# A change to a kernel

A Trainium2 kernel in Tile. Each change is traced through the code before it is run; then its result is given, and at the end why.

## The inputs

From the reference program:

~~~python
D_MODEL = 2048
BATCH = 1
SEQ = 256
DEPTH = 1
DEC_BATCH = 8
DEC_SEQ = 16
PAST_LEN = 512
CHUNK = 64
Q_BLOCK = 128
EPS = 1e-6
MLA_HEADS = 8
Q_LORA = 512
KV_LORA = 512
NOPE_DIM = 128
ROPE_DIM = 64
V_DIM = 128
ROPE_THETA = 10000.0
MLA_SCALE = (NOPE_DIM + ROPE_DIM) ** -0.5
GLA_HEADS = 4
GLA_DK = 128
GLA_DV = 256
GATE_RANK = 16
GATE_TAU = 16.0
MLA_WIDTH = MLA_HEADS * V_DIM
GLA_WIDTH = GLA_HEADS * GLA_DV
MIX_WIDTH = MLA_WIDTH + GLA_WIDTH
IN_SPLITS = (Q_LORA, KV_LORA, ROPE_DIM, GLA_HEADS * GLA_DK, GLA_HEADS * GLA_DK, GLA_WIDTH, GATE_RANK, GLA_WIDTH)
D_IN = Q_LORA + KV_LORA + ROPE_DIM + 2 * GLA_HEADS * GLA_DK + GLA_WIDTH + GATE_RANK + GLA_WIDTH
D_FF = -(-8 * D_MODEL // (3 * 256)) * 256
PLE_DIM = 256
kernel_name = "hybrid_mla_gla_streaming_step"
_drawn_inputs = setup_inputs
def setup_inputs(seed: int = 0) -> dict:
    key = jax.random.key(seed)
    ks = jax.random.split(key, 32)
    def nrm(k, shape, scale):
        return jax.random.normal(k, shape, jnp.float32) * scale
    def gain(k, n):
        return 1.0 + 0.05 * jax.random.normal(k, (DEPTH, n), jnp.float32)
    return {
        "x_prompt": nrm(ks[0], (BATCH, SEQ, D_MODEL), 1.0),
        "x_sample": nrm(ks[1], (DEC_BATCH, DEC_SEQ, D_MODEL), 1.0),
        "cache_ckv": nrm(ks[2], (DEPTH, DEC_BATCH, PAST_LEN, KV_LORA), 1.0),
        "cache_krope": nrm(ks[3], (DEPTH, DEC_BATCH, PAST_LEN, ROPE_DIM), 1.0),
        "state_gla": nrm(ks[4], (DEPTH, DEC_BATCH, GLA_HEADS, GLA_DK, GLA_DV), 2.0),
        "p_prompt": nrm(ks[5], (DEPTH, BATCH, SEQ, PLE_DIM), 1.0),
        "p_sample": nrm(ks[6], (DEPTH, DEC_BATCH, DEC_SEQ, PLE_DIM), 1.0),
        "g_pre_mix": gain(ks[7], D_MODEL),
        "w_in": nrm(ks[8], (DEPTH, D_MODEL, D_IN), D_MODEL ** -0.5),
        "g_q": gain(ks[9], Q_LORA),
        "w_uq": nrm(ks[10], (DEPTH, Q_LORA, MLA_HEADS * (NOPE_DIM + ROPE_DIM)), Q_LORA ** -0.5),
        "w_uk": nrm(ks[11], (DEPTH, KV_LORA, MLA_HEADS, NOPE_DIM), KV_LORA ** -0.5),
        "g_kv": gain(ks[12], KV_LORA),
        "w_ga": nrm(ks[13], (DEPTH, GATE_RANK, GLA_HEADS * GLA_DK), GATE_RANK ** -0.5),
        "b_ga": nrm(ks[14], (DEPTH, GLA_HEADS * GLA_DK), 0.1),
        "w_uv": nrm(ks[15], (DEPTH, KV_LORA, MLA_HEADS, V_DIM), KV_LORA ** -0.5),
        "g_gla": gain(ks[16], GLA_DV),
        "w_out": nrm(ks[17], (DEPTH, MIX_WIDTH, D_MODEL), MIX_WIDTH ** -0.5),
        "g_post_mix": gain(ks[18], D_MODEL),
        "g_pre_ffn": gain(ks[19], D_MODEL),
        "w_gate": nrm(ks[20], (DEPTH, D_MODEL, D_FF), D_MODEL ** -0.5),
        "w_up": nrm(ks[21], (DEPTH, D_MODEL, D_FF), D_MODEL ** -0.5),
        "w_down": nrm(ks[22], (DEPTH, D_FF, D_MODEL), D_FF ** -0.5),
        "g_post_ffn": gain(ks[23], D_MODEL),
        "w_ple": nrm(ks[24], (DEPTH, PLE_DIM, D_MODEL), PLE_DIM ** -0.5),
        "w_ple_gate": nrm(ks[25], (DEPTH, D_MODEL, D_MODEL), D_MODEL ** -0.5),
    }
def setup_inputs(seed=0):
    import zlib
    import numpy as np
    out = dict(_drawn_inputs(seed))
    spreads = {}
    factors = {'g_q': 6.184}
    for name, (base, spread) in spreads.items():
        noise = np.random.default_rng([zlib.crc32(name.encode()), seed]).standard_normal(out[name].shape)
        drawn = base * np.exp(spread * noise) if base else spread * noise
        out[name] = __import__('jax').numpy.asarray(drawn.astype(out[name].dtype))
    for name, factor in factors.items():
        out[name] = (out[name] * factor).astype(out[name].dtype)
    return out
~~~

## The kernel

This version passes the check below. Parts that the changes do not touch are left out, as marked.

~~~python
from contextlib import ExitStack
import numpy as np
import concourse.bass as bass
import concourse.tile as tile
from concourse import mybir
from concourse._compat import with_exitstack
F32 = mybir.dt.float32
F32R = mybir.dt.float32r
AF = mybir.ActivationFunctionType
ALU = mybir.AluOpType
AX = mybir.AxisListType
P = 128
DM = 2048
TP = 256
NB = 8
LB = 16
TS = NB * LB
T = TP + TS
NK = DM // P
PAST = 512
EPS = 1e-6
CKV = 512
NOPE = 128
ROPE = 64
NH = 8
GH = 4
DV = 256
# ... lines 28 to 31 left out
QG_SCALE = float(128 ** -0.5)
LEVELS = ((64, 32, 16, 8, 4, 2, 1), (64, 32, 16, 8, 4, 2, 1), (8, 4, 2, 1))
LV = (64, 32, 16, 8, 4, 2, 1)
# ... lines 35 to 40 left out
NCST = C_DSW + P
D_UP, D_US, D_LV = 0, P, 2 * P
D_PAR = D_LV + 64 * len(LV)
NDST = D_PAR + 2
G_PRE, G_POST, G_FPRE, G_FPOST, G_Q, G_KV, G_GLA = 0, 16, 32, 48, 64, 68, 72
NG = 74
@with_exitstack
def layer(ctx: ExitStack, tc: tile.TileContext, I, O):
    nc = tc.nc
    pe, dve, act, pool, sp = nc.tensor, nc.vector, nc.scalar, nc.gpsimd, nc.sync
    const = ctx.enter_context(tc.tile_pool(name="const", bufs=1))
    stream = ctx.enter_context(tc.tile_pool(name="stream", bufs=3))
    acts = ctx.enter_context(tc.tile_pool(name="acts", bufs=1))
    psum = ctx.enter_context(tc.tile_pool(name="psum", bufs=4, space=bass.MemoryType.PSUM))
    def bank(name, tag="g"):
        return psum.tile([P, 512], F32, name=name, tag=tag)
    def load(src, cols, parts=P):
        raw = stream.tile([P, 2048], F32, name="raw", tag="raw")
        sp.dma_start(out=raw[:parts, :cols], in_=src)
        return raw
    def split(raw, cols, step=1024):
        out = []
        for c in range(0, cols, step):
            n = min(step, cols - c)
            h = stream.tile([P, 1024], F32R, name="wh", tag="wh")
            l = stream.tile([P, 1024], F32R, name="wl", tag="wl")
            act.copy(out=h[:, :n], in_=raw[:, c:c + n])
            dve.tensor_tensor(out=l[:, :n], in0=raw[:, c:c + n], in1=h.bitcast(F32)[:, :n], op=ALU.subtract)
            out.append((h, l))
        return out
    def weights(src, cols=2048, step=1024):
        with tc.high_priority(offset=PRIO):
            return split(load(src, cols), cols, step)
    def mm3(out, w, a, start, stop):
        pe.matmul(out, lhsT=w[0], rhs=a[0], start=start, stop=False)
        pe.matmul(out, lhsT=w[0], rhs=a[1], start=False, stop=False)
# ... lines 77 to 90 stand in the diff
    epst = const.tile([P, 3], F32, name="epst")
    dve.memset(epst[:, 0:1], EPS)
    dve.memset(epst[:, 1:2], 1.0)
    dve.memset(epst[:, 2:3], float(np.log(SCALE)))
    def g(col, n=0):
        return gains[:, col + n:col + n + 1]
    def rstd(out, total, n, logscale=False):
        act.activation(out=out, in_=total, func=AF.Ln, scale=1.0 / n, bias=epst[:, 0:1])
        if logscale:
# ... lines 100 to 131 stand in the diff
            if c == 3:
                order = [(k, n) for n in range(4) for k in range(4)]
            for k, n in order:
# ... lines 135 to 141 stand in the diff
    mla = mla_stack.enter_context(tc.tile_pool(name="mla", bufs=1))
    cst = mla.tile([P, NCST], F32, name="cst")
    ckv = mla.tile([P, 4, T], F32, name="ckv")
    cqn = mla.tile([P, 4, T], F32, name="cqn")
    krd = mla.tile([P, T], F32, name="krd")
    gla_stack = ExitStack()
    gla = gla_stack.enter_context(tc.tile_pool(name="gla", bufs=1))
    def tmp(pl, shape=(P, 512), bufs=6):
# ... lines 150 to 197 stand in the diff
    def win_tile(name, m=P):
        if m == P:
            subs = weights(I["win"][next(win)])
            ps = bank(name)
            gemm(ps[:, :T], subs, a, NK)
        else:
            subs = weights(I["wmisc"], NK * m, 8 * m)
# ... lines 205 to 216 stand in the diff
    dve.memset(glr[64:96], 1.0)
# ... lines 218 to 224 stand in the diff
    rstd(rxt, pr[:, 0:3], DM)
    for c in range(3):
        pz = bank("pz", "s")
        pe.matmul(pz, lhsT=glr[64:81, c * P:(c + 1) * P], rhs=wga[64:81], start=True, stop=True)
        e = tmp(gla)
        act.activation(out=e, in_=pz, func=AF.Abs)
        act.activation(out=e, in_=e, func=AF.Exp, scale=-1.0)
        act.activation(out=e, in_=e, func=AF.Ln, bias=epst[:, 1:2])
        la = tmp(gla)
        dve.scalar_tensor_tensor(out=la, in0=pz, scalar=0.0, in1=e, op0=ALU.min, op1=ALU.subtract)
        pb = bank("pb", "s")
# ... lines 236 to 248 stand in the diff
            nb = 512 // (2 * m)
            d = tmp(gla)
            d3 = d.rearrange("p (x s) -> p x s", s=2 * m)
            b3 = b2.rearrange("p (x s) -> p x s", s=2 * m)
            dve.tensor_tensor(out=d3, in0=b3, in1=b3[:, :, m - 1:m].broadcast_to([P, nb, 2 * m]), op=ALU.subtract)
            act.activation(out=d3[:, :, :m], in_=d3[:, :, :m], func=AF.Exp, scale=-1.0)
            act.activation(out=d3[:, :, m:], in_=d3[:, :, m:], func=AF.Exp)
            ke = tmp(gla)
            dve.tensor_tensor(out=ke, in0=k2, in1=d, op=ALU.mult)
            qe = tmp(gla)
            dve.tensor_tensor(out=qe[:, :256].rearrange("p (x s) -> p x s", s=m),
                              in0=q2.rearrange("p (x s) -> p x s", s=2 * m)[:, :, m:], in1=d3[:, :, m:], op=ALU.mult)
            pl = bank("pl", "s")
            for h in range(GH):
                pe.matmul(pl[:, h * 64:(h + 1) * 64], lhsT=ke[:, h * P:(h + 1) * P], rhs=qe[:, h * 64:(h + 1) * 64],
                          start=True, stop=True)
            lm = dst[:, D_LV + 64 * LV.index(m):D_LV + 64 * LV.index(m) + 64]
            mk = tmp(gla)
            dve.tensor_tensor(out=mk[:, :256].rearrange("p (h t) -> p h t", h=GH),
                              in0=pl[:, :256].rearrange("p (h t) -> p h t", h=GH),
                              in1=lm.unsqueeze(1).broadcast_to([P, GH, 64]), op=ALU.mult)
            a3 = att.rearrange("p h (x s) -> p (h x) s", s=2 * m)[:, :, m:]
            dve.tensor_tensor(out=a3, in0=a3, in1=mk[:, :256].rearrange("p (x s) -> p x s", s=m), op=ALU.add)
    for half in range(2):
        banks = [bank("v") for _ in range(3)]
        for q in range(4):
            subs = weights(I["wvg"][4 * half + q])
            order = [(k, c) for k in range(4) for c in range(3)]
            if q == 3:
# ... lines 278 to 284 stand in the diff
                pe.matmul(banks[c], lhsT=al, rhs=wh, start=False, stop=last)
        for c in range(3):
            act.activation(out=vt[:, c, half * 512:(half + 1) * 512], in_=banks[c], func=AF.Copy, scale=rxt[:, c:c + 1])
    for j in range(8):
        ps = win_tile("r")
        oj = og[:, j // 2, j % 2]
        dve.tensor_tensor(out=oj, in0=ps[:, :T], in1=rx, op=ALU.mult)
        z = ev()
        act.activation(out=z, in_=oj, func=AF.Exp, scale=-1.0)
# ... lines 294 to 315 stand in the diff
        s = [tmp(gla) for _ in range(2)]
        for v in range(2):
            act.activation(out=s[v], in_=po[v], func=AF.Square)
        dve.tensor_tensor(out=s[0], in0=s[0], in1=s[1], op=ALU.add)
        ro = tmp(gla)
        rstd(ro, col_sums(s[0], 512, "so"), DV)
        r3 = ro.rearrange("p (h t) -> p h t", h=GH)
        for v in range(2):
            ov = og[:, :, v, sl]
            pool.tensor_tensor(out=ov, in0=ov, in1=r3, op=ALU.mult)
            dve.scalar_tensor_tensor(out=ov, in0=po[v].rearrange("p (h t) -> p h t", h=GH), scalar=g(G_GLA, v), in1=ov,
                                     op0=ALU.mult, op1=ALU.mult)
    eb = gla.tile([P, GH], F32, name="eb")
# ... lines 329 to 335 stand in the diff
                o = po[v][:, h * P:(h + 1) * P]
                col = h * DV + v * P
                pe.matmul(o, lhsT=vt[:, c, col:col + P], rhs=at_[c][:, h, :], start=True, stop=c == 0)
# ... lines 339 to 345 stand in the diff
            pst = bank("pst", "s")
            for h in (2 * i, 2 * i + 1):
                pe.matmul(pst[:, (h % 2) * DV:(h % 2 + 1) * DV], lhsT=kd[:, h * P:(h + 1) * P],
                          rhs=vt[:, c, h * DV:(h + 1) * DV], start=True, stop=True)
            if c == 0:
                act.copy(out=s1[:, 2 * i:2 * i + 2], in_=pst.rearrange("p (h v) -> p h v", h=2))
            else:
                for h in (2 * i, 2 * i + 1):
                    dve.scalar_tensor_tensor(out=s1[:, h], in0=s1[:, h], scalar=eb[:, h:h + 1],
# ... lines 355 to 386 stand in the diff
                                         in1=pst[:, e * DV:(e + 1) * DV], op0=ALU.mult, op1=ALU.add)
            pool.dma_start(out=O["gla_s"][2 * b2:2 * b2 + 2, h].rearrange("b d v -> d b v"), in_=s0)
    outputs(2, po)
    def norm4(name, z, gcol, logscale):
        ss = ev()
        for n in range(4):
            ps = win_tile(name)
            dve.tensor_tensor(out=z[:, n], in0=ps[:, :T], in1=rx, op=ALU.mult)
            if n == 0:
                act.activation(out=ss, in_=z[:, n], func=AF.Square)
            else:
                sq = ev()
                act.activation(out=sq[:, :T], in_=z[:, n], func=AF.Square)
                dve.tensor_tensor(out=ss, in0=ss, in1=sq[:, :T], op=ALU.add)
        rstd(ss, col_sums(ss, T, name + "p"), 512, logscale)
        for n in range(4):
            dve.scalar_tensor_tensor(out=z[:, n], in0=z[:, n], scalar=g(gcol, n), in1=ss, op0=ALU.mult, op1=ALU.mult)
    norm4("ckv", ckv, G_KV, False)
    pool.dma_start(out=O["ckvT"].rearrange("(n p) t -> p n t", p=P), in_=ckv)
    norm4("cq", cqn, G_Q, True)
    cos, sin = cst[:, C_COS:C_COS + T], cst[:, C_SIN:C_SIN + T]
    pdup, psw = bank("pdup", "s"), bank("psw", "s")
    pe.matmul(pdup[:, :T], lhsT=cst[0:64, C_DUP:C_DUP + P], rhs=kr, start=True, stop=True)
    pe.matmul(psw[:, :T], lhsT=cst[0:64, C_DSW:C_DSW + P], rhs=kr, start=True, stop=True)
    kt2 = tmp(gla)
    dve.tensor_tensor(out=krd, in0=pdup[:, :T], in1=cos, op=ALU.mult)
# ... lines 413 to 442 stand in the diff
    act.copy(out=ckn, in_=pt)
    dve.memset(qrs, 0.0)
    for cch in range(3):
        for s, w in enumerate(weights(I["wuq"][cch])):
            for n in range(2):
                nt = 4 * cch + 2 * s + n
# ... lines 449 to 467 stand in the diff
                    rows = slice(64 * e, 64 * e + 64)
                    dve.tensor_tensor(out=qrs[rows, :, 2 * j + e, :],
                                      in0=q1[rows, TP:T].rearrange("p (b t) -> p b t", t=LB),
                                      in1=q2[rows, TP:T].rearrange("p (b t) -> p b t", t=LB), op=ALU.add)
    smask = cst[:, C_SM:C_SM + 3 * P]
    for hp in range(4):
        if hp % 2 == 0:
            wk = weights(I["wuk"][hp // 2])
            wv = weights(I["wuv"][hp // 2])
        kw, vw = wk[hp % 2], wv[hp % 2]
        kn = att_p.tile([P, 2, TP], F32, name="kn", tag="kn", bufs=2)
        pkn = bank("pkn")
        for n in range(2):
            for k in range(4):
                col = (4 * n + k) * P
                mm3(pkn[:, n * TP:(n + 1) * TP], at(kw, slice(None), slice(col, col + P)), (ckh[:, k], ckl[:, k]),
                    k == 0, k == 3)
        act.copy(out=kn, in_=pkn.rearrange("p (n t) -> p n t", n=2))
# ... lines 486 to 498 left out
        for n in range(2):
            h = 2 * hp + n
            rows = slice(64 * n, 64 * n + 64)
# ... lines 502 to 507 left out
        for i, (sv, n) in enumerate(views):
            dve.tensor_reduce(out=st[:, 0, i], in_=sv, op=ALU.max, axis=AX.X, negate=True)
            for n in range(2):
                act.activation(out=sv[:, n], in_=sv[:, n], func=AF.Exp, bias=st[:, 0, i, n:n + 1],
                               accum_out=st[:, 1, i, n:n + 1])
        dve.reciprocal(out=st[:, 1], in_=st[:, 1])
        for i, (sv, n) in enumerate(views):
            dve.tensor_tensor(out=sv, in0=sv, in1=st[:, 1, i].unsqueeze(2).broadcast_to([P, 2, n]), op=ALU.mult)
        pT = att_p.tile([P, 2, 3, P], F32, name="pT", tag="pT", bufs=2)
        for n in range(2):
            ptr = bank("ptr", "s")
            for j in range(3):
                pe.transpose(out=ptr[:, j * P:(j + 1) * P], in_=s[:, n, j * P:(j + 1) * P], identity=ident)
            act.copy(out=pT[:, n], in_=ptr[:, :3 * P].rearrange("p (j q) -> p j q", j=3))
        po = bank("po", "s")
        for n in range(2):
            vn = slice(n * P, (n + 1) * P)
            o = po[:, n * TP:n * TP + P]
            pe.matmul(o, lhsT=vp[:, 0, vn], rhs=pT[:, n, 0], start=True, stop=True)
# ... lines 527 to 533 stand in the diff
    for cch in range(2):
        with tc.high_priority(offset=PRIO):
            w = load(I["wukT"][cch], 2048)
        for n in range(4):
            h = 4 * cch + n
            ps = bank("pql")
            for j in range(4):
                pe.matmul(ps[:, j * P:(j + 1) * P], lhsT=w[:, (4 * n + j) * P:(4 * n + j + 1) * P], rhs=qns[:, h],
                          start=True, stop=True)
            for j in range(4):
                (act.copy if j % 2 else dve.tensor_copy)(
                    out=ql[:, j, :, h, :], in_=ps[:, j * P:(j + 1) * P].rearrange("p (b t) -> p b t", b=NB))
# ... lines 546 to 552 stand in the diff
        with tc.high_priority(offset=PRIO // 4):
            pool.dma_start(out=keys[:, 0:4, :PAST], in_=I["ckT"][b])
            pool.dma_start(out=keys[:, 4, :PAST], in_=I["crT"][b])
            sp.dma_start(out=vals, in_=I["ck"][b])
        new = slice(TP + b * LB, TP + (b + 1) * LB)
        pool.tensor_copy(out=keys[:, 0:4, PAST:], in_=ckv[:, :, new])
        pool.tensor_copy(out=keys[:, 4, PAST:], in_=krd[:, new])
        sc = []
        for i in range(2):
            ps = bank("psc")
            for j in range(5):
                q = ql[:, j, b] if j < 4 else qrs[:, b]
                pe.matmul(ps[:, :HK], lhsT=q.rearrange("p h t -> p (h t)"), rhs=keys[:, j, i * HK:(i + 1) * HK],
                          start=j == 0, stop=j == 4)
            sc.append(ps)
# ... lines 568 to 573 left out
        for n, (dst, src) in enumerate(((p[:, :HK], sc[0][:, :HK]), (p[:, HK:PAST], sc[1][:, :PAST - HK]),
                                        (p[:, PAST + b * LB:PAST + (b + 1) * LB], sc[1][:, PAST - HK:HK]))):
            act.activation(out=dst, in_=src, func=AF.Exp, bias=st[:, 2:3], accum_out=st[:, 3 + n:4 + n])
        dve.tensor_reduce(out=st[:, 6:7], in_=st[:, 3:6], op=ALU.add, axis=AX.X)
        dve.reciprocal(out=st[:, 6:7], in_=st[:, 6:7])
# ... lines 579 to 585 left out
        act.copy(out=pT[:, 4], in_=ptn[:, :P])
        po = bank("pol", "s")
        for j in range(4):
            o = po[:, j * P:(j + 1) * P]
            for k in range(4):
                pe.matmul(o, lhsT=vals[:, k, j * P:(j + 1) * P], rhs=pT[:, k], start=k == 0, stop=False)
            pe.matmul(o, lhsT=ckn[:, j * P:(j + 1) * P], rhs=pT[:, 4], start=False, stop=True)
        for j in range(4):
            (act.copy if j % 2 else dve.tensor_copy)(
                out=ol[:, j, :, b, :], in_=po[:, j * P:(j + 1) * P].rearrange("p (h t) -> p h t", h=NH))
    for cch in range(2):
        with tc.high_priority(offset=PRIO):
            w = load(I["wuv"][cch], 2048)
        ps = bank("puv")
        for n in range(4):
# ... lines 601 to 607 stand in the diff
    ffn = ctx.enter_context(tc.tile_pool(name="ffn", bufs=1, reuse_waits="tile"))
# ... lines 609 to 621 stand in the diff
        gemm(ps, weights(I["wout"][n]), mix, NK)
        act.copy(out=acc[:, n], in_=ps)
        sq_add(sm, acc[:, n], n == 0)
# ... lines 625 to 631 stand in the diff
    def embedding(c):
        pT = load(I["pT"], 2 * T)[:, :2 * T].rearrange("p (k t) -> p k t", k=2)
        hl = []
        for k in range(2):
            h = ffn.tile([P, T], F32R, name="ph", tag="sh", bufs=10)
            l = ffn.tile([P, T], F32R, name="pl", tag="sl", bufs=10)
            act.copy(out=h, in_=pT[:, k])
            dve.tensor_tensor(out=l, in0=pT[:, k], in1=h.bitcast(F32), op=ALU.subtract)
            hl.append((h, l))
        for s, w in enumerate(weights(I["wple"][c])):
            for n in range(4):
                ps = bank("ple")[:, :T]
                for k in range(2):
                    col = (2 * n + k) * P
                    mm3(ps, at(w, slice(None), slice(col, col + P)), hl[k], k == 0, k == 1)
                if c == 0:
                    e = ffn.tile([P, T], F32, name="emb", tag="emb", bufs=8)
                else:
# ... lines 650 to 669 stand in the diff
        act.activation(out=z, in_=z, func=AF.Silu)
        y = tmp(ffn, (P, T), 6)
        dve.tensor_tensor(out=y, in0=pu, in1=rf, op=ALU.mult)
        dve.tensor_tensor(out=z, in0=z, in1=y, op=ALU.mult)
        h = ffn.tile([P, T], F32R, name="sh", tag="sh", bufs=10)
        l = ffn.tile([P, T], F32R, name="sl", tag="sl", bufs=10)
        act.copy(out=h, in_=z)
        dve.tensor_tensor(out=l, in0=z, in1=h.bitcast(F32), op=ALU.subtract)
        return h, l
    def gate_up(j):
        if j < 2:
            return gated(first[j], first[2 + j])
        ps = []
        for i in range(2):
            pb = bank("gu")[:, :T]
# ... lines 685 to 687 left out
    sd = ffn.tile([P, T], F32, name="sd", tag="sm", bufs=2)
# ... lines 689 to 692 left out
    for gi, gn in enumerate(FGROUPS):
        while len(ready) < gn + (1 if todo and len(todo) > 0 else 0) and todo:
            ready.append(gate_up(todo.pop(0)))
        for n in range(NK):
            if n % 2 == 0:
                per = gn * P
                subs = weights(I[f"wd{gi}"][n // 2], 2 * per, per)
            ps = bank("dn")[:, :T]
            w = subs[n % 2]
            for k in range(gn):
                mm3(ps, at(w, slice(None), slice(k * P, (k + 1) * P)), ready[k], k == 0, k == gn - 1)
            if gi == 0:
                act.copy(out=acc[:, n], in_=ps)
            else:
                dve.tensor_tensor(out=acc[:, n], in0=acc[:, n], in1=ps, op=ALU.add)
# ... lines 708 to 718 stand in the diff
            ps = first[n]
        else:
            ps = bank("pg")[:, :T]
            gemm(ps, weights(I["wpg"][n - 4]), h2, NK)
        z = tmp(ffn, (P, T), 6)
        act.activation(out=z, in_=ps, func=AF.Sigmoid)
        dve.tensor_tensor(out=z, in0=z, in1=emb[n], op=ALU.mult)
        dve.tensor_tensor(out=z, in0=z, in1=hh[:, n], op=ALU.add)
        pool.dma_start(out=O["yT"][n * P:(n + 1) * P, :], in_=z)
def _by_out(w):
    k, n = w.shape
    return np.ascontiguousarray(w.reshape(k // P, P, n // P, P).transpose(2, 1, 0, 3)).reshape(n // P, P, k)
def _by_k(w):
    return np.ascontiguousarray(w.reshape(4, 4, P, 512).transpose(0, 2, 1, 3)).reshape(4, P, 2048)
# ... lines 733 to 736 left out
def _constants():
# ... lines 738 to 740 left out
    for base, rows in ((C_SW, P), (C_DSW, 64)):
# ... lines 742 to 760 left out
    for x, m in enumerate(LV):
        col = np.arange(64)
# ... lines 763 to 766 left out
def kernel(**inputs):
# ... lines 768 to 775 left out
    cq, ckv, kr, qg, kg, vg, glr, rg = (w[:, i:j] for i, j in zip(cut[:-1], cut[1:]))
# ... lines 777 to 812 left out
    at = 0
# ... lines 814 to 818 left out
    feeds, I, O = {}, {}, {}
    for name, v in arrays.items():
        v = np.ascontiguousarray(v)
        feeds[f"in_{name}"] = v
        I[name] = nc.dram_tensor(f"in_{name}", v.shape, mybir.dt.from_np(v.dtype), kind="ExternalInput").ap()
    for name, shape in outs.items():
        O[name] = nc.dram_tensor(f"out_{name}", shape, F32, kind="ExternalOutput").ap()
# ... lines 826 to 839 left out
~~~

## The check

Each version is built for the chip and then run in the instruction-level simulator with its race detector on. The run must end, and the outputs must be finite and agree with the reference within bounds. A version can fail by a data race, a semaphore race, a deadlock, NaN or inf, wrong values, a read of memory that it has not written, or a refusal by the build. The simulator fills memory that was never written with NaN and refuses most reads of bytes that still belong to an earlier tile. Tile gives a tile its slot at its first write; tiles of one tag take their slots in the order in which the code first writes them, while other ready work may be reordered; a deadlock over slots is found when the kernel is built. The race detector takes semaphore waits and drains, with what follows from them, as order. Queue order serves between TensorE's matmuls and transposes, except in the row-tile case below; on another engine it does not order a compute instruction's write after an earlier compute instruction's read, whatever the distance. It also counts as data races, when nothing orders them, two engines on one PSUM bank and 32-partition quadrant, reads included; two matmuls from different row tiles of one tiling mode into one bank and quadrant; and two Pool instructions in which different Q7 cores both read or both write the same 16 partitions, the cores being counted from each operand's start partition. A wait on an engine's compute instruction covers its earlier compute instructions. Most reads of SBUF or PSUM bytes last written under another tensor's name are refused, padding included.

## Change 1, to the kernel above

~~~diff
--- before.py
+++ after.py
@@ -77,14 +77,19 @@
         pe.matmul(out, lhsT=w[1], rhs=a[0], start=False, stop=stop)
     def at(hl, *idx):
         return hl[0][idx], hl[1][idx]
-    def to_hl(hl, idx, src):
-        h, l = at(hl, *idx)
+    def to_hl(hl, src):
+        h, l = hl
         act.copy(out=h, in_=src)
         dve.tensor_tensor(out=l, in0=src, in1=h.bitcast(F32), op=ALU.subtract)
+    def scaled_hl(hl, src, gain):
+        h, l = hl
+        act.activation(out=h, in_=src, func=AF.Copy, scale=gain)
+        dve.scalar_tensor_tensor(out=l, in0=src, scalar=gain, in1=h.bitcast(F32), op0=ALU.mult, op1=ALU.subtract)
     PRIO = 3000
     act.preload_act_table_set("natural_log_exp_and_others")
     gains = const.tile([P, NG], F32, name="gains")
-    sp.dma_start(out=gains, in_=I["gains"])
+    with tc.high_priority(offset=2 * PRIO):
+        sp.dma_start(out=gains, in_=I["gains"])
     base = const.tile([P, 2 * P], F32, name="base")
     ident = base[:, :P]
     ones = base[:, P:]
@@ -100,32 +105,40 @@
             act.activation(out=out, in_=out, func=AF.Exp, scale=-0.5, bias=epst[:, 2:3])
         else:
             act.activation(out=out, in_=out, func=AF.Exp, scale=-0.5)
-    def rsqrt(out, total, n):
-        act.activation(out=out, in_=total, func=AF.Sqrt, scale=1.0 / n, bias=epst[:, 0:1])
-        dve.reciprocal(out=out, in_=out)
     def col_sums(src, width, name):
         ps = bank(name, "s")
         pe.matmul(ps[:, :width], lhsT=ones, rhs=src, start=True, stop=True)
         return ps[:, :width]
-    def act_pair(name):
-        h = acts.tile([P, NK, T], F32R, name=name + "h", tag="ah")
-        l = acts.tile([P, NK, T], F32R, name=name + "l", tag="al")
-        return h, l
+    class Pair:
+        def __init__(self, name):
+            self.parts = [[acts.tile([P, 8, T], F32R, name=f"{name}{x}{i}", tag=f"a{x}{i}") for i in range(2)] for x in "hl"]
+        def __call__(self, k, t=slice(None)):
+            if isinstance(k, slice):
+                i, k = k.start // 8, slice(k.start % 8, k.stop - 8 * (k.start // 8))
+            else:
+                i, k = k // 8, k % 8
+            return self.parts[0][i][:, k, t], self.parts[1][i][:, k, t]
     def gemm(out, subs, a, nk, m=P, per=8):
         for k in range(nk):
             w = subs[k // per]
             c = (k % per) * m
-            mm3(out, at(w, slice(None), slice(c, c + m)), at(a, slice(None), k), k == 0, k == nk - 1)
+            mm3(out, at(w, slice(None), slice(c, c + m)), a(k), k == 0, k == nk - 1)
     def gemm_group(srcs, a, name, before=None):
         banks = [bank(f"{name}{n}") for n in range(4)]
         for c in range(4):
-            if before:
-                before(c)
             if c == 0:
                 subs = []
+                raw = stream.tile([P, 2048], F32, name="raw", tag="raw")
                 for k in range(4):
-                    subs += weights(srcs[c][:, k * 512:(k + 1) * 512], 512)
+                    if before:
+                        before(k)
+                    with tc.high_priority(offset=PRIO):
+                        piece = raw[:, k * 512:(k + 1) * 512]
+                        sp.dma_start(out=piece, in_=srcs[0][:, k * 512:(k + 1) * 512])
+                        subs += split(piece, 512)
             else:
+                if before:
+                    before(4 * c, 4)
                 subs = weights(srcs[c])
             per = 1 if c == 0 else 2
             order = [(k, n) for k in range(4) for n in range(4)]
@@ -135,7 +148,7 @@
                 w = subs[k // per]
                 col = (k % per) * 512 + n * P
                 kk = 4 * c + k
-                mm3(banks[n][:, :T], at(w, slice(None), slice(col, col + P)), at(a, slice(None), kk),
+                mm3(banks[n][:, :T], at(w, slice(None), slice(col, col + P)), a(kk),
                     kk == 0, kk == NK - 1)
         return [b[:, :T] for b in banks]
     mla_stack = ExitStack()
@@ -150,48 +163,41 @@
         return pl.tile(list(shape), F32, name="tmp", tag="tmp", bufs=bufs)
     def ev():
         return gla.tile([P, T], F32, name="ev", tag="ev", bufs=3)
-    a = act_pair("a")
-    dst = gla.tile([P, NDST], F32, name="dst")
+    a = Pair("a")
     ssx = gla.tile([P, T], F32, name="ssx")
     wga = gla.tile([P, 512], F32, name="wga")
-    qg = gla.tile([P, 3, GH, P], F32, name="qg")
-    kg = gla.tile([P, 3, GH, P], F32, name="kg")
-    bc = gla.tile([P, 3, GH, P], F32, name="bc")
-    at_ = [gla.tile([P, GH, P], F32, name=f"att{c}") for c in range(3)]
     rxt = gla.tile([P, 3], F32, name="rxt")
     rx = gla.tile([P, T], F32, name="rx")
     glr = gla.tile([P, T], F32, name="glr")
+    dst = gla.tile([P, NDST], F32, name="dst")
+    def prompt_and_samples(name):
+        p2 = gla.tile([P, 2, GH, P], F32, name=name + "p", tag="w4", bufs=4)
+        return [p2[:, 0], p2[:, 1], gla.tile([P, GH, P], F32, name=name + "s")]
+    qg, kg, bc, at_ = (prompt_and_samples(n) for n in ("qg", "kg", "bc", "att"))
     vt = gla.tile([P, 3, GH * DV], F32, name="vt")
     s1 = gla.tile([P, GH, DV], F32, name="s1")
     og = gla.tile([P, GH, 2, T], F32, name="og")
-    xs = []
-    def load_x(c):
+    raw_x = stream.tile([P, 2048], F32, name="raw", tag="raw")
+    def load_x(k0, n=1):
         with tc.high_priority(offset=PRIO):
-            if c == 0:
-                xr = stream.tile([P, 2048], F32, name="raw", tag="raw")
-                for j in range(4):
-                    sp.dma_start(out=xr[:, j * T:(j + 1) * T], in_=I["xT"][:, j, :])
+            if n == 1:
+                xr = raw_x[:, k0 * T:(k0 + 1) * T]
+                sp.dma_start(out=xr, in_=I["xT"][:, k0, :])
             else:
-                xr = load(I["xT"][:, 4 * c:4 * c + 4, :], 4 * T)
-            for j in range(4):
-                k = 4 * c + j
-                xk = xr[:, j * T:(j + 1) * T]
-                act.activation(out=a[0][:, k], in_=xk, func=AF.Copy, scale=g(G_PRE, k))
-                dve.scalar_tensor_tensor(out=a[1][:, k], in0=xk, scalar=g(G_PRE, k), in1=a[0][:, k].bitcast(F32),
-                                         op0=ALU.mult, op1=ALU.subtract)
-        for j in range(4):
+                xr = load(I["xT"][:, k0:k0 + n, :], n * T)
+            for j in range(n):
+                scaled_hl(a(k0 + j), xr[:, j * T:(j + 1) * T], g(G_PRE, k0 + j))
+        for j in range(n):
             xk = xr[:, j * T:(j + 1) * T]
-            if c + j == 0:
+            if k0 + j == 0:
                 pool.tensor_tensor(out=ssx, in0=xk, in1=xk, op=ALU.mult)
             else:
                 sq = ev()
                 pool.tensor_tensor(out=sq, in0=xk, in1=xk, op=ALU.mult)
                 dve.tensor_tensor(out=ssx, in0=ssx, in1=sq, op=ALU.add)
-        if c == 1:
-            sp.dma_start(out=base, in_=I["base"])
-            sp.dma_start(out=dst, in_=I["dst"])
-            sp.dma_start(out=cst, in_=I["cst"])
-        if c == 3:
+        if k0 == 12:
+            for t, n in ((base, "base"), (dst, "dst"), (wga[64:81], "wga"), (cst, "cst")):
+                sp.dma_start(out=t, in_=I[n])
             with tc.high_priority(offset=PRIO // 2):
                 rstd(rx, col_sums(ssx, T, "sx"), DM)
     win = iter(range(29))
@@ -205,12 +211,11 @@
             ps = bank(name)
             gemm(ps[:m, :T], subs, a, NK, m=m)
         return ps
-    kg = gla.tile([P, 3, GH, P], F32, name="kg")
-    rx3 = rx.rearrange("p (c t) -> p c t", c=3)
     for h, ps in enumerate(gemm_group(I["wqg"], a, "qg", load_x)):
-        dve.scalar_tensor_tensor(out=qg[:, :, h, :], in0=ps.rearrange("p (c t) -> p c t", c=3), scalar=QG_SCALE,
-                                 in1=rx3, op0=ALU.mult, op1=ALU.mult)
-    sp.dma_start(out=wga[64:81], in_=I["wga"])
+        for c in range(3):
+            sl = slice(c * P, (c + 1) * P)
+            dve.scalar_tensor_tensor(out=qg[c][:, h, :], in0=ps[:, sl], scalar=QG_SCALE, in1=rx[:, sl],
+                                     op0=ALU.mult, op1=ALU.mult)
     misc = win_tile("misc", 80)
     kr = glr[0:64]
     dve.tensor_tensor(out=kr, in0=misc[0:64, :T], in1=rx[0:64], op=ALU.mult)
@@ -218,7 +223,9 @@
     dve.tensor_tensor(out=glr[64:80], in0=misc[64:80, :T], in1=rx[64:80], op=ALU.mult)
     for h in range(GH):
         ps = win_tile("kg")
-        dve.tensor_tensor(out=kg[:, :, h, :], in0=ps[:, :T].rearrange("p (c t) -> p c t", c=3), in1=rx3, op=ALU.mult)
+        for c in range(3):
+            sl = slice(c * P, (c + 1) * P)
+            dve.tensor_tensor(out=kg[c][:, h, :], in0=ps[:, sl], in1=rx[:, sl], op=ALU.mult)
     pr = bank("pr", "s")
     for c in range(3):
         pe.matmul(pr[:, c:c + 1], lhsT=ssx[:, c * P:(c + 1) * P], rhs=ones[:, 0:1], start=True, stop=True)
@@ -236,13 +243,13 @@
         u = dst[:, D_UP:D_UP + P] if c < 2 else dst[:, D_US:D_US + P]
         for h in range(GH):
             pe.matmul(pb[:, h * P:(h + 1) * P], lhsT=la[:, h * P:(h + 1) * P], rhs=u, start=True, stop=True)
-        act.copy(out=bc[:, c].rearrange("p h t -> p (h t)"), in_=pb)
+        act.copy(out=bc[c].rearrange("p h t -> p (h t)"), in_=pb)
     for c in range(3):
-        q2, k2, b2 = (x[:, c].rearrange("p h t -> p (h t)") for x in (qg, kg, bc))
+        q2, k2, b2 = (x[c].rearrange("p h t -> p (h t)") for x in (qg, kg, bc))
         att = at_[c]
         pd = bank("pd", "s")
         for h in range(GH):
-            pe.matmul(pd[:, h * P:(h + 1) * P], lhsT=kg[:, c, h, :], rhs=qg[:, c, h, :], start=True, stop=True)
+            pe.matmul(pd[:, h * P:(h + 1) * P], lhsT=kg[c][:, h, :], rhs=qg[c][:, h, :], start=True, stop=True)
         dve.tensor_tensor(out=att, in0=pd.rearrange("p (h t) -> p h t", h=GH),
                           in1=ident.unsqueeze(1).broadcast_to([P, GH, P]), op=ALU.mult)
         for m in LEVELS[c]:
@@ -278,7 +285,7 @@
                 order = [(k, c) for c in range(3) for k in range(4)]
             for k, c in order:
                 wh, wl = at(subs[k // 2], slice(None), slice((k % 2) * 512, (k % 2) * 512 + 512))
-                ah, al = at(a, slice(None), 4 * q + k, slice(c * P, (c + 1) * P))
+                ah, al = a(4 * q + k, slice(c * P, (c + 1) * P))
                 first, last = q + k == 0, 4 * q + k == NK - 1
                 pe.matmul(banks[c], lhsT=ah, rhs=wh, start=first, stop=False)
                 pe.matmul(banks[c], lhsT=ah, rhs=wl, start=False, stop=False)
@@ -294,22 +301,18 @@
         act.activation(out=z, in_=z, func=AF.Ln, bias=epst[:, 1:2])
         act.activation(out=z, in_=z, func=AF.Exp, scale=-1.0)
         dve.tensor_tensor(out=oj, in0=oj, in1=z, op=ALU.mult)
-    def decayed_keys(c, last):
+    def decay_to_end(c, last):
         d = tmp(gla)
         d3 = d.rearrange("p (x s) -> p x s", s=last)
-        b3 = bc[:, c].rearrange("p h t -> p (h t)").rearrange("p (x s) -> p x s", s=last)
+        b3 = bc[c].rearrange("p h t -> p (h t)").rearrange("p (x s) -> p x s", s=last)
         dve.tensor_tensor(out=d3, in0=b3[:, :, last - 1:last].broadcast_to([P, 512 // last, last]), in1=b3,
                           op=ALU.subtract)
         act.activation(out=d, in_=d, func=AF.Exp)
-        dve.tensor_tensor(out=d, in0=d, in1=kg[:, c].rearrange("p h t -> p (h t)"), op=ALU.mult)
-        pk = bank("pk", "s")
-        for h in range(GH):
-            pe.transpose(out=pk[:, h * P:(h + 1) * P], in_=d[:, h * P:(h + 1) * P], identity=ident)
-        return pk
+        return d
     def scaled_queries(c):
         qe = gla.tile([P, GH, P], F32, name="qeb", tag="qeb", bufs=1)
-        act.activation(out=qe, in_=bc[:, c], func=AF.Exp)
-        dve.tensor_tensor(out=qe, in0=qe, in1=qg[:, c], op=ALU.mult)
+        act.activation(out=qe, in_=bc[c], func=AF.Exp)
+        dve.tensor_tensor(out=qe, in0=qe, in1=qg[c], op=ALU.mult)
         return qe
     def outputs(c, po):
         sl = slice(c * P, (c + 1) * P)
@@ -329,7 +332,7 @@
     for c in range(2):
         if c == 1:
             qe = scaled_queries(1)
-            act.activation(out=eb, in_=bc[:, 1, :, P - 1], func=AF.Exp)
+            act.activation(out=eb, in_=bc[1][:, :, P - 1], func=AF.Exp)
         po = [bank("po", "s") for _ in range(2)]
         for v in range(2):
             for h in range(GH):
@@ -339,7 +342,11 @@
                 if c == 1:
                     pe.matmul(o, lhsT=s1[:, h, v * P:(v + 1) * P], rhs=qe[:, h, :], start=False, stop=True)
         outputs(c, po)
-        pk = decayed_keys(c, P)
+        d = decay_to_end(c, P)
+        dve.tensor_tensor(out=d, in0=d, in1=kg[c].rearrange("p h t -> p (h t)"), op=ALU.mult)
+        pk = bank("pk", "s")
+        for h in range(GH):
+            pe.transpose(out=pk[:, h * P:(h + 1) * P], in_=d[:, h * P:(h + 1) * P], identity=ident)
         kd = tmp(gla)
         act.copy(out=kd, in_=pk)
         for i in range(2):
@@ -355,32 +362,63 @@
                                              in1=pst[:, (h % 2) * DV:(h % 2 + 1) * DV], op0=ALU.mult, op1=ALU.add)
     pool.dma_start(out=O["gla_p"].rearrange("h d v -> d h v"), in_=s1)
     qe = scaled_queries(2)
-    pk = decayed_keys(2, LB)
-    kde, kdo = tmp(gla), tmp(gla)
-    act.activation(out=kde, in_=pk, func=AF.Copy, scale=dst[:, D_PAR:D_PAR + 1])
-    act.activation(out=kdo, in_=pk, func=AF.Copy, scale=dst[:, D_PAR + 1:D_PAR + 2])
+    d = decay_to_end(2, LB).rearrange("p (h t) -> p h t", h=GH)
     ebs = gla.tile([P, GH, NB], F32, name="ebs")
-    act.activation(out=ebs, in_=bc[:, 2].rearrange("p h (b t) -> p h b t", t=LB)[:, :, :, LB - 1], func=AF.Exp)
+    act.activation(out=ebs, in_=bc[2].rearrange("p h (b t) -> p h b t", t=LB)[:, :, :, LB - 1], func=AF.Exp)
+    vl = []
+    for i in range(2):
+        vi = vt[:, 2, i * 512:(i + 1) * 512]
+        vh = gla.tile([P, 512], F32R, name="vh", tag="tmp", bufs=6)
+        act.copy(out=vh, in_=vi)
+        l = gla.tile([P, 512], F32, name="vl", tag="tmp", bufs=6)
+        dve.tensor_tensor(out=l, in0=vi, in1=vh.bitcast(F32), op=ALU.subtract)
+        vl.append(l)
+    zero = gla.tile([P, 512], F32R, name="zero", tag="tmp", bufs=6)
+    pool.memset(zero.bitcast(F32), 0.0)
     po = [bank("po", "s") for _ in range(2)]
-    for h in range(GH):
-        o = [po[v][:, h * P:(h + 1) * P] for v in range(2)]
-        for v in range(2):
+    for v in range(2):
+        pe.matmul(po[v], lhsT=zero[:, :P], rhs=zero, start=True, stop=False)
+        for h in range(GH):
             col = h * DV + v * P
-            pe.matmul(o[v], lhsT=vt[:, 2, col:col + P], rhs=at_[2][:, h, :], start=True, stop=False)
-        for b2 in range(NB // 2):
+            pe.matmul(po[v][:, h * P:(h + 1) * P], lhsT=vt[:, 2, col:col + P], rhs=at_[2][:, h, :], start=False, stop=False)
+    for b2 in range(NB // 2):
+        toks = slice(32 * b2, 32 * b2 + 32)
+        pk = bank("pk", "s")
+        k4 = tmp(gla)
+        dve.tensor_tensor(out=k4.rearrange("p (h r t) -> p h r t", h=GH, r=4),
+                          in0=d[:, :, toks].unsqueeze(2).broadcast_to([P, GH, 4, 32]),
+                          in1=kg[2][:, :, toks].unsqueeze(2).broadcast_to([P, GH, 4, 32]), op=ALU.mult)
+        for h in range(GH):
+            pe.transpose(out=pk[:, h * P:(h + 1) * P], in_=k4[:, h * P:(h + 1) * P], identity=ident)
+        ks = gla.tile([P, 2, 512], F32R, name="ks", tag="w4", bufs=4)
+        for e in range(2):
+            par = dst[:, D_PAR + e:D_PAR + e + 1]
+            act.activation(out=ks[:, e], in_=pk, func=AF.Copy, scale=par)
+            lo = ks[64:128, e]
+            dve.scalar_tensor_tensor(out=lo, in0=pk[64:128], scalar=par[64:128], in1=lo.bitcast(F32),
+                                     op0=ALU.mult, op1=ALU.subtract)
+        vs = gla.tile([P, 2, 512], F32R, name="vs", tag="w4", bufs=4)
+        for r in range(4):
+            rows = slice(32 * r, 32 * r + 32)
+            if r % 2 == 0:
+                act.copy(out=vs[rows], in_=vt[toks, 2].rearrange("p (i v) -> p i v", i=2))
+            else:
+                for i in range(2):
+                    dve.tensor_copy(out=vs[rows, i], in_=vl[i][toks])
+        for h in range(GH):
             s0 = gla.tile([P, 2, DV], F32, name="s0", tag="s0", bufs=5)
-            with tc.high_priority(offset=PRIO // 2):
+            with tc.high_priority(offset=400):
                 pool.dma_start(out=s0, in_=I["state"][2 * b2:2 * b2 + 2, h].rearrange("b d v -> d b v"))
             pst = bank("pst", "s")
-            rows = slice(32 * b2, 32 * b2 + 32)
             for e in range(2):
                 b = 2 * b2 + e
                 for v in range(2):
-                    pe.matmul(o[v][:, b * LB:(b + 1) * LB], lhsT=s0[:, e, v * P:(v + 1) * P],
-                              rhs=qe[:, h, b * LB:(b + 1) * LB], start=False, stop=b == NB - 1)
+                    last = b2 == NB // 2 - 1 and h == GH - 1 and e == 1
+                    pe.matmul(po[v][:, h * P + b * LB:h * P + (b + 1) * LB], lhsT=s0[:, e, v * P:(v + 1) * P],
+                              rhs=qe[:, h, b * LB:(b + 1) * LB], start=False, stop=last)
             for e in range(2):
-                pe.matmul(pst[:, e * DV:(e + 1) * DV], lhsT=(kde, kdo)[e][rows, h * P:(h + 1) * P],
-                          rhs=vt[rows, 2, h * DV:(h + 1) * DV], start=True, stop=True)
+                pe.matmul(pst[:, e * DV:(e + 1) * DV], lhsT=ks[:, e, h * P:(h + 1) * P],
+                          rhs=vs[:, h // 2, (h % 2) * DV:(h % 2 + 1) * DV], start=True, stop=True)
             for e in range(2):
                 b = 2 * b2 + e
                 dve.scalar_tensor_tensor(out=s0[:, e], in0=s0[:, e], scalar=ebs[:, h, b:b + 1],
@@ -413,30 +451,29 @@
     dve.tensor_tensor(out=kt2[:, :T], in0=psw[:, :T], in1=sin, op=ALU.mult)
     dve.tensor_tensor(out=krd, in0=krd, in1=kt2[:, :T], op=ALU.add)
     pool.dma_start(out=O["krT"], in_=krd[0:64])
-    mix = act_pair("mix")
+    cqhl = acts.tile([P, 8, T], F32R, name="cqhl", tag="al1")
+    mix = Pair("mix")
     for c in range(3):
         sl = slice(c * P, (c + 1) * P)
-        to_hl(mix, (slice(None), slice(0, 8), sl), og[:, :, :, sl].rearrange("p h v t -> p (h v) t"))
+        to_hl(mix(slice(0, 8), sl), og[:, :, :, sl].rearrange("p h v t -> p (h v) t"))
     gla_stack.close()
     at_stack = ExitStack()
     att = at_stack.enter_context(tc.tile_pool(name="attn", bufs=1, reuse_waits="tile"))
     attr = at_stack.enter_context(tc.tile_pool(name="attr", bufs=1, reuse_waits="tile", side="right"))
     ap_stack = ExitStack()
     att_p = ap_stack.enter_context(tc.tile_pool(name="attp", bufs=1, reuse_waits="tile"))
-    ckn = att.tile([P, CKV], F32, name="ckn")
+    ql = attr.tile([P, 4, NB, NH, LB], F32, name="ql")
+    ckn = attr.tile([P, CKV], F32, name="ckn")
+    qrs = attr.tile([P, NB, NH, LB], F32, name="qrs")
     qns = att.tile([P, NH, TS], F32, name="qns")
-    qrs = att.tile([P, NB, NH, LB], F32, name="qrs")
-    ql = attr.tile([P, 4, NB, NH, LB], F32, name="ql")
-    cqh = att_p.tile([P, 4, T], F32R, name="cqh")
-    cql = att_p.tile([P, 4, T], F32R, name="cql")
     qn = att_p.tile([P, NH, TP], F32, name="qn")
     ckh = att_p.tile([P, 4, TP], F32R, name="ckh")
     ckl = att_p.tile([P, 4, TP], F32R, name="ckl")
     qrp = att_p.tile([P, 4, TP], F32, name="qrp")
     for n in range(4):
-        to_hl((cqh, cql), (slice(None), n), cqn[:, n])
+        to_hl((cqhl[:, n], cqhl[:, 4 + n]), cqn[:, n])
     for n in range(4):
-        to_hl((ckh, ckl), (slice(None), n), ckv[:, n, :TP])
+        to_hl((ckh[:, n], ckl[:, n]), ckv[:, n, :TP])
     pt = bank("pt", "s")
     for n in range(4):
         pe.transpose(out=pt[:, n * P:(n + 1) * P], in_=ckv[:, n, TP:], identity=ident)
@@ -449,19 +486,19 @@
                 ps = bank("uq")
                 for k in range(4):
                     col = (4 * n + k) * P
-                    mm3(ps[:, :T], at(w, slice(None), slice(col, col + P)), (cqh[:, k], cql[:, k]), k == 0, k == 3)
+                    mm3(ps[:, :T], at(w, slice(None), slice(col, col + P)), (cqhl[:, k], cqhl[:, 4 + k]), k == 0, k == 3)
                 if nt < NH:
                     act.copy(out=qn[:, nt], in_=ps[:, :TP])
                     act.copy(out=qns[:, nt], in_=ps[:, TP:T])
                     continue
                 j = nt - NH
-                qr = tmp(att_p, (P, T), 3)
+                qr = tmp(att_p, (P, T), 2)
                 act.copy(out=qr[:, :T], in_=ps[:, :T])
                 psw = bank("psw", "s")
                 pe.matmul(psw[:, :T], lhsT=cst[:, C_SW:C_SW + P], rhs=qr[:, :T], start=True, stop=True)
-                q2 = tmp(att_p, (P, T), 3)
+                q2 = tmp(att_p, (P, T), 2)
                 dve.tensor_tensor(out=q2[:, :T], in0=psw[:, :T], in1=sin, op=ALU.mult)
-                q1 = tmp(att_p, (P, T), 3)
+                q1 = qr
                 dve.tensor_tensor(out=q1[:, :T], in0=qr[:, :T], in1=cos, op=ALU.mult)
                 dve.tensor_tensor(out=qrp[:, j], in0=q1[:, :TP], in1=q2[:, :TP], op=ALU.add)
                 for e in range(2):
@@ -527,7 +564,7 @@
             o = po[:, n * TP + P:(n + 1) * TP]
             pe.matmul(o, lhsT=vp[:, 0, vn], rhs=pT[:, n, 1], start=True, stop=False)
             pe.matmul(o, lhsT=vp[:, 1, vn], rhs=pT[:, n, 2], start=False, stop=True)
-        to_hl(mix, (slice(None), slice(8 + 2 * hp, 10 + 2 * hp), slice(0, TP)), po.rearrange("p (n t) -> p n t", n=2))
+        to_hl(mix(slice(8 + 2 * hp, 10 + 2 * hp), slice(0, TP)), po.rearrange("p (n t) -> p n t", n=2))
     ap_stack.close()
     ap_stack = ExitStack()
     att_p = ap_stack.enter_context(tc.tile_pool(name="atts", bufs=1, reuse_waits="tile"))
@@ -546,7 +583,7 @@
     NKEY = PAST + LB
     HK = NKEY // 2
     for b in range(NB):
-        keys = att_p.tile([P, 5, NKEY], F32, name="keys", tag="keys", bufs=2)
+        keys = attr.tile([P, 5, NKEY], F32, name="keys", tag="keys", bufs=2)
         if b == 0:
             ol = att_p.tile([P, 4, NH, NB, LB], F32, name="ol")
         vals = stream.tile([P, 4, CKV], F32, name="raw", tag="raw")
@@ -601,7 +638,7 @@
             for k in range(4):
                 pe.matmul(ps[:, n * P:(n + 1) * P], lhsT=w[:, (4 * n + k) * P:(4 * n + k + 1) * P],
                           rhs=ol[:, k, 4 * cch + n].rearrange("p b t -> p (b t)"), start=k == 0, stop=k == 3)
-        to_hl(mix, (slice(None), slice(8 + 4 * cch, 12 + 4 * cch), slice(TP, T)), ps.rearrange("p (n t) -> p n t", n=4))
+        to_hl(mix(slice(8 + 4 * cch, 12 + 4 * cch), slice(TP, T)), ps.rearrange("p (n t) -> p n t", n=4))
     ap_stack.close()
     at_stack.close()
     mla_stack.close()
@@ -609,13 +646,13 @@
     hh = ffn.tile([P, NK, T], F32, name="hh")
     pool.dma_start(out=hh, in_=I["xT"])
     acc = ffn.tile([P, NK, T], F32, name="acc")
-    def sq_add(ss, src, first):
+    def sq_add(ss, src, first, eng=dve):
         if first:
             act.activation(out=ss, in_=src, func=AF.Square)
         else:
             q = tmp(ffn, (P, T), 6)
             act.activation(out=q, in_=src, func=AF.Square)
-            dve.tensor_tensor(out=ss, in0=ss, in1=q, op=ALU.add)
+            eng.tensor_tensor(out=ss, in0=ss, in1=q, op=ALU.add)
     sm = ffn.tile([P, T], F32, name="sm", tag="sm", bufs=2)
     for n in range(NK):
         ps = bank("mix")[:, :T]
@@ -625,7 +662,7 @@
     def residual(ss, gcol):
         for n in range(NK):
             t = tmp(ffn, (P, T), 6)
-            pool.tensor_tensor(out=t, in0=acc[:, n], in1=ss, op=ALU.mult)
+            (dve if n < 2 else pool).tensor_tensor(out=t, in0=acc[:, n], in1=ss, op=ALU.mult)
             dve.scalar_tensor_tensor(out=hh[:, n], in0=t, scalar=g(gcol, n), in1=hh[:, n], op0=ALU.mult, op1=ALU.add)
             yield n
     emb = []
@@ -650,20 +687,18 @@
                     e = ffn.tile([P, T], F32, name="emb", tag="sh" if n % 2 else "sl", bufs=10)
                 act.copy(out=e, in_=ps)
                 emb.append(e)
-    rsqrt(sm, col_sums(sm, T, "sr"), DM)
+    rstd(sm, col_sums(sm, T, "sr"), DM)
     embedding(0)
-    f = act_pair("f")
+    f = Pair("f")
     sf = ffn.tile([P, T], F32, name="sf", tag="sm", bufs=2)
     for n in residual(sm, G_POST):
-        act.activation(out=f[0][:, n], in_=hh[:, n], func=AF.Copy, scale=g(G_FPRE, n))
-        dve.scalar_tensor_tensor(out=f[1][:, n], in0=hh[:, n], scalar=g(G_FPRE, n), in1=f[0][:, n].bitcast(F32),
-                                 op0=ALU.mult, op1=ALU.subtract)
+        scaled_hl(f(n), hh[:, n], g(G_FPRE, n))
     rf = ffn.tile([P, T], F32, name="rf")
     first = gemm_group(I["wgu0"], f, "gu")
     with tc.high_priority(offset=PRIO // 20):
         for n in range(NK):
-            sq_add(sf, hh[:, n], n == 0)
-        rsqrt(rf, col_sums(sf, T, "sfp"), DM)
+            sq_add(sf, hh[:, n], n == 0, pool)
+        rstd(rf, col_sums(sf, T, "sfp"), DM)
     def gated(pg, pu):
         z = tmp(ffn, (P, T), 6)
         dve.tensor_tensor(out=z, in0=pg, in1=rf, op=ALU.mult)
@@ -708,11 +743,11 @@
             if gi == len(FGROUPS) - 1:
                 sq_add(sd, acc[:, n], n == 0)
         ready = ready[gn:]
-    rsqrt(sd, col_sums(sd, T, "sr"), DM)
+    rstd(sd, col_sums(sd, T, "sr"), DM)
     embedding(1)
-    h2 = act_pair("h2")
+    h2 = Pair("h2")
     for n in residual(sd, G_FPOST):
-        to_hl(h2, (slice(None), n), hh[:, n])
+        to_hl(h2(n), hh[:, n])
     first = gemm_group(I["wpg0"], h2, "pg")
     for n in range(NK):
         if n < 4:
~~~

### Trace

1. The diff, hunk by hunk.
 - `to_hl` takes a pair. `scaled_hl` is new. The `gains` DMA gets priority.
 - `rsqrt` is gone. `act_pair` becomes `Pair`: tags `ah0`, `ah1`, `al0`, `al1`, each [P,8,T].
 - `gemm_group` loads its first weights into one `raw` tile in four pieces. `load_x(k0, n)` moves the `base`, `dst`, `wga`, `cst` loads to `k0 == 12`.
 - `qg`, `kg`, `bc` become lists, as `at_` was: prompt halves in tag `w4` (4 slots), samples alone.
 - The sample state update goes from 32-row fp32 matmuls to 128-row F32R with `vh`, `vl`, `zero`, `k4`, `ks`, `vs`. `po` accumulates with b2 outermost.
 - `cqhl` takes tag `al1`. `ckn`, `qrs`, `keys` move to `attr`. RoPE `tmp` drops to 2 slots with `q1 = qr`.
 - `sq_add` gets `eng`. `residual` uses `dve` for n < 2. `rstd` replaces `rsqrt`.

2. `Pair.__call__`. Trips: `a(0)` gives part 0 column 0, `a(7)` part 0 column 7, `a(15)` part 1 column 7. Slices: `slice(0, 8)` gives part 0, 0:8. `slice(8, 10)` gives part 1, 0:2. `slice(14, 16)` gives part 1, 6:8. `slice(12, 16)` gives part 1, 4:8, since stop is 16-8. No slice crosses 8. All sixteen columns of `mix` are written: 0..7 from `og` for three token blocks, 8..15 over 0:TP from `hp` and over TP:T from `cch`. `gemm(..., mix, NK)` reads nothing unwritten.

3. Tag `al1`, one slot: a.l1, `cqhl`, mix.l1, f.l1, h2.l1. Could `cqhl` and mix.l1 hold each other up? `cqhl` is first written by `to_hl((cqhl[:, n], cqhl[:, 4 + n]), cqn[:, n])`, after the last `a` gemm in `norm4("cq", ...)`. Its last reader is the `uq` matmul. Mix.l1 is first written by `to_hl(mix(slice(8 + 2 * hp, ...` in the later hp loop. The earlier mix writes touch only parts 0. The order is acyclic.

4. Start-up loads. `raw_x` holds four 384-column pieces, 1536 of 2048. Trip k=0: `load_x(0)` writes `raw_x[:, 0:384]`, then piece 0 of `raw` is loaded and split into one `wh`/`wl`. By k=3, four `wh` tiles exist against `bufs=3`. The fourth waits for the k=0 matmuls, which need only `subs[0]` and `a(0)`. Neither depends on piece 3, so the slot frees. For c=1,2,3, `before(4 * c, 4)` passes k0 = 4, 8, 12. `k0 == 12` is reached once, and the `base` DMA stands before `col_sums(ssx, ...)` reads `ones`. `wga`, `dst` and `cst` are read only later. `gains` is issued before `scaled_hl`.

5. Tag `w4`. First writes: qg, kg, bc, att prompt tiles, four slots of 4096 bytes. Then `ks`, `vs` for b2=0. Who still needs the old tiles? After c=1 of the output loop, `qe` and `eb` are made from the prompt halves, at_[1] is read, and kg[1] is multiplied. The sample code uses only index 2, which is a separate tile. So each prompt tile drains independently of `ks`. By b2=2 the slots of b2=0 are wanted, and its `pst` matmuls precede them. Bytes: before, four times 6144 = 24576; after, 16384 + 4*2048 = 24576. No growth.

6. Tag `tmp`, six slots: `d`, vh0, l0, vh1, l1, `zero`, then `k4`. At `k4` the vh tiles are dead after their subtraction, so a slot exists. The loop holds `d`, l0, l1 and one or two `k4`. `outputs(2, po)` asks for three after the last readers of `d` and `vl`. No cycle.

7. PSUM tag `s`, four banks: two `po`, then pk, pst x4, pk... `po` leaves two. pk is released after the `ks` reads, which need no later `s` bank. ACT and DVE both read pk, but Tile orders same-bank pairs. Closed.

8. Accumulation in `po`. With b2 outermost, a `start=True` per h would erase the bits of the other heads. Code: `pe.matmul(po[v], lhsT=zero[:, :P], rhs=zero, start=True, stop=False)` covers 512 columns and 128 partitions, setting every bit over zeros, and all others have `start=False`. The Trainium skill's PSUM page says such writes accumulate where the bit is set. Interleaved transposes and `pst` starts lie in other banks. `stop` appears on the last 16 columns only; by that page it has no effect on the data. Row tiles: every operand now spans 128 partitions, so no row-tile mixture occurs.

9. The split product. `k4` column h*128+32r+t holds d*kg of token 32*b2+t. After the transpose, partition 32r+t has it for each r. `ks[:, e]` is rounded pk times parity, and partitions 64..127 become pk*par minus that, the low part. `vs` rows r=0,2 take `vt[toks, 2]` rounded, r=1,3 take `vl`. The sum over r is kh*vh + kh*vl + kl*vh + kl*vl. Parity at 32r+t depends on (t//16)%2, as token 32*b2+t had it. Last trip b2=3: toks 96:128, in range. rhs for h=3: `vs[:, 1, 256:512]` equals columns 768:1024. Values hold.

10. Operand legality. `lo`, `pk[64:128]` and `par[64:128]` all start at 64, with one PSUM tensor input. `vs[rows]` copies move between quadrant starts with a single input, so the two-SBUF-input hang does not apply. The broadcast inputs have three free dimensions (128, 0, 1), matching the three 3-D patterns of tensor_tensor. `pool.memset(zero.bitcast(F32), 0.0)` writes SBUF under the same tensor. Might the builder want an F32R-typed producer for the matmul? The Trainium skill does not say; zero is the same in both types. This remains open.

11. RoPE in place. `qr` is read by the `psw` matmul, then overwritten by `q1 = qr` times cos, elementwise in place. Tile orders write after read. Two tiles live, two slots; the next `qr` waits for the adds of this trip, which do not need it.

12. Attention space. Known bytes: `attr` grows from 16384 to 16384+2048+4096+2*10560 = 43648. `att` falls from 10240 to 4096. `att_p` loses 2*6144+1536 = 13824. Net +7296 in the prompt phase. Outside `att_p`: stream 49152, acts 49152, mla 13824 plus `cst`, const about 1.4 KB, `att` and `attr` 47744. `cst` width and lines 486 to 498 are left out, so the total cannot be formed. The dropped third `tmp` slot does not offset all of it.

13. `keys` in `attr`: two slots, written for each b by the same DMAs and Pool copies; all five planes and 528 columns are covered as read. It can now load during the prompt phase, with `reuse_waits="tile"` guarding old bytes.

14. FFN. `rstd(sm, ...)` reads PSUM, writes `sm`, then Exp(-0.5*Ln(.)) equals the inverse root. `sq_add(..., pool)` has SBUF operands at partition 0, so core mapping matches. In `residual`, `acc` and `ss` are SBUF, legal for both engines. `to_hl(h2(n), ...)` and `scaled_hl(f(n), ...)` write every n in 0..15 before `a(kk)` reads.

15. Weighing. No race, cycle or arithmetic slip was found. The riskiest new access is the b2-outer accumulation into `po`, closed by the `zero` matmul over the whole bank. What stays uncertain is the build: attention space, and the F32-typed memset feeding an F32R matmul. The forecast is a pass.

Verdict before the run: it passes the check (chance of passing: 73 in 100).

### Result

The version passed the check.

## Why change 1 passed

A near version deadlocked:

~~~text
DeadlockException: Deadlock detected!
Tile keys_3907 (needed by I-3909, InstDMACopy from kernel.py::591) is waiting for a slot of tag 'keys' (without tag= or offset=, a tile's tag is its name) of pool 'attr' (bufs=2); all of that tag's slots are held by keys_3774, keys_3841.
Tile tmp_3189 (needed by I-3190, InstTensorTensor from kernel.py::502) is waiting for a slot of tag 'tmp' (without tag= or offset=, a tile's tag is its name) of pool 'attp' (bufs=2); all of that tag's slots are held by tmp_3183, tmp_3187.
[cut]
~~~

From that version to this one:

~~~diff
--- before.py
+++ after.py
@@ -499,5 +499,5 @@
                 q2 = tmp(att_p, (P, T), 2)
                 dve.tensor_tensor(out=q2[:, :T], in0=psw[:, :T], in1=sin, op=ALU.mult)
-                q1 = tmp(att_p, (P, T), 2)
+                q1 = qr
                 dve.tensor_tensor(out=q1[:, :T], in0=qr[:, :T], in1=cos, op=ALU.mult)
                 dve.tensor_tensor(out=qrp[:, j], in0=q1[:, :TP], in1=q2[:, :TP], op=ALU.add)
~~~

The place that could most easily break is the RoPE block, where tag `tmp` of `att_p` falls from three slots to two. `q1 = qr` keeps it right. `qr` takes one slot and `q2` the other. `qr` is read by the `psw` matmul and then overwritten elementwise by its product with `cos`, so no third tile is requested. The adds then read both tiles and free them for the next trip.

The near version had `q1 = tmp(att_p, (P, T), 2)`. Its write needs a slot while `qr` is still to be read by that same multiply, and `q2` is still to be read by the adds that also need `q1`. Neither holder can be released before `q1` exists. The message shows this: `tmp_3189`, needed by the `InstTensorTensor` I-3190, waits while `tmp_3183` and `tmp_3187` hold both slots; these are likely `q1`, `qr` and `q2`. The wait of `keys_3907` is likely a consequence: the two earlier `keys` tiles are released only by sample attention, which reads `qrs`, and the blocked adds fill it.

The deciding rule, a slot held until a tile's last access and a cycle refused at the build, comes from the message and the check. The `po` sums rest separately on the `zero` matmul, which starts the whole bank once.

The trace in hindsight. The forecast was right. Step 11 decided it: two live tiles, two slots, and adds that do not need the next `qr`. Step 15 names the `po` accumulation as riskiest, while the near run points to step 11; both are closed by printed lines.

The recounts agree: `w4` plus the sample tiles 24576 bytes, `attr` 43648, `att_p` less 13824, net +7296.

The pass settles two open doubts for the builder and the simulator: the space of step 12, whose total rested on left-out lines, and the F32 `memset` feeding an F32R matmul in step 10. It does not settle the second for the chip, where nothing was run.

To carry over. When a change cuts the slots of a rotating tag, count the tiles of one trip that must be live at each first write, including the inputs of the instruction that makes that write. An output needs a slot of its own unless it is written over a tile already held, such as an input in place, whose other readers are ordered before it.
